# A change to a kernel

A Trainium2 kernel in Tile. Each change is traced through the code before it is run; then its result is given, and at the end why.

## The inputs

From the reference program:

~~~python
D_MODEL = 1024
BATCH = 1
SEQ = 1024
DEPTH = 1
CHUNK = 64
Q_BLOCK = 128
MIX = D_MODEL
W_LRU = MIX // 2
LRU_BLOCKS = 8
LRU_BW = W_LRU // LRU_BLOCKS
LRU_C = 8.0
CONV_A = 4
SB_HEADS = 4
SB_DH = MIX // 4 // SB_HEADS
SB_W = SB_HEADS * SB_DH
DF_HEADS = 4
DF_DV = MIX // 4 // DF_HEADS
DF_DQK = DF_DV // 2
DF_W = DF_HEADS * DF_DV
D_FF = ((8 * D_MODEL // 3 + 255) // 256) * 256
CONV_FF = 3
EPS = 1e-6
IN_SIZES = [W_LRU, W_LRU, SB_W, SB_W, SB_W, DF_W, DF_W, DF_W]
P_IN = sum(IN_SIZES)
kernel_name = 'hybrid_rglru_stickbreak_diffattn_convffn'
_drawn_inputs = setup_inputs
def setup_inputs(seed: int = 0) -> dict:
    key = jax.random.key(seed)
    ks = jax.random.split(key, 24)
    f32 = jnp.float32
    def nrm(k, shape, fan_in):
        return jax.random.normal(k, shape, f32) * (fan_in ** -0.5)
    def gain(k, shape):
        return 1.0 + 0.02 * jax.random.normal(k, shape, f32)
    def small(k, shape):
        return 0.01 * jax.random.normal(k, shape, f32)
    a_c = jax.random.uniform(ks[8], (DEPTH, W_LRU), f32, minval=0.9, maxval=0.999)
    a_base = a_c ** (1.0 / LRU_C)
    return {
        'x': jax.random.normal(ks[0], (BATCH, SEQ, D_MODEL), f32),
        'norm1_g': gain(ks[1], (DEPTH, D_MODEL)),
        'w_in': nrm(ks[2], (DEPTH, D_MODEL, P_IN), D_MODEL),
        'conv_a_w': nrm(ks[3], (DEPTH, CONV_A, W_LRU), CONV_A),
        'conv_a_b': small(ks[4], (DEPTH, W_LRU)),
        'w_rgate': nrm(ks[5], (DEPTH, LRU_BLOCKS, LRU_BW, LRU_BW), LRU_BW),
        'b_rgate': small(ks[6], (DEPTH, W_LRU)),
        'w_igate': nrm(ks[7], (DEPTH, LRU_BLOCKS, LRU_BW, LRU_BW), LRU_BW),
        'b_igate': small(ks[9], (DEPTH, W_LRU)),
        'lru_lambda': jnp.log(a_base) - jnp.log1p(-a_base),
        'lam_q1': 0.1 * jax.random.normal(ks[10], (DEPTH, DF_DQK), f32),
        'lam_k1': 0.1 * jax.random.normal(ks[11], (DEPTH, DF_DQK), f32),
        'lam_q2': 0.1 * jax.random.normal(ks[12], (DEPTH, DF_DQK), f32),
        'lam_k2': 0.1 * jax.random.normal(ks[13], (DEPTH, DF_DQK), f32),
        'subln_g': gain(ks[14], (DEPTH, DF_DV)),
        'w_out': nrm(ks[15], (DEPTH, MIX, D_MODEL), MIX),
        'norm2_g': gain(ks[16], (DEPTH, D_MODEL)),
        'w_ff_up': nrm(ks[17], (DEPTH, D_MODEL, 2 * D_FF), D_MODEL),
        'conv_ff_w': nrm(ks[18], (DEPTH, CONV_FF, 2 * D_FF), CONV_FF),
        'conv_ff_b': small(ks[19], (DEPTH, 2 * D_FF)),
        'w_ff_down': nrm(ks[20], (DEPTH, D_FF, D_MODEL), D_FF),
        'final_g': gain(ks[21], (D_MODEL,)),
    }
def setup_inputs(seed=0):
    import zlib
    import numpy as np
    out = dict(_drawn_inputs(seed))
    spreads = {}
    factors = {'norm1_g': 2.986,
     'b_rgate': 31.432,
     'b_igate': 30.299,
     'lam_q2': 200.0,
     'subln_g': 26.122,
     'norm2_g': 4.36,
     'conv_ff_b': 23.028,
     'final_g': 20.753,
     'conv_a_b': 3.01}
    for name, (base, spread) in spreads.items():
        noise = np.random.default_rng([zlib.crc32(name.encode()), seed]).standard_normal(out[name].shape)
        drawn = base * np.exp(spread * noise) if base else spread * noise
        out[name] = __import__('jax').numpy.asarray(drawn.astype(out[name].dtype))
    for name, factor in factors.items():
        out[name] = (out[name] * factor).astype(out[name].dtype)
    return out
~~~

## The kernel

This version passes the check below. Parts that the changes do not touch are left out, as marked.

~~~python
from contextlib import ExitStack
import concourse.bass as bass
import concourse.tile as tile
from concourse import bass_utils, mybir
from concourse.masks import make_identity
from concourse._compat import with_exitstack
F32 = mybir.dt.float32
F32R = mybir.dt.float32r
I32 = mybir.dt.int32
AF = mybir.ActivationFunctionType
ALU = mybir.AluOpType
PSUM = bass.MemoryType.PSUM
DRAM = bass.MemoryType.DRAM
P = 128
S = 1024
D = 1024
KT = D // P
HALF = 512
EPS = 1e-6
D_FF = 2816
NF = D_FF // P
LRU_C = 8.0
DF_SCALE = 32.0 ** -0.5
SB_SCALE = 64.0 ** -0.5
SLOPES = [2.0 ** (-2.0 * (h + 1)) for h in range(4)]
BIG = 1.0e30
LAM_INIT = 0.8 - 0.6 * 1.0
RSQRT_SEED = 0x5F3759DF
WARM = 14
WARM_T = 4
START = "n0 n1 t0 n2 t1 n3 t2 s1 t3 n4 s2 n5 t4 n6 t5 n7 s3 t6 t7".split()
VECTOR_HI = range(3, 23)
QUOTA = [5.0] * 32 + [4.0] * 16 + [4.8] * 10 + [0.0] * 6
CHORES = (1, 1, 2, 2, 2, 2, 2, 2)
P_COPY = "AAAAAAAA"
REST = (0, 1, 1, 1, 1, 9, 0, 0)
@with_exitstack
def hybrid_trunk(ctx: ExitStack, tc: tile.TileContext, x, norm1_g, w_in, conv_a_w, conv_a_b,
# ... lines 39 to 42 left out
    class Ordered:
        def __init__(self, engine):
            self.engine, self.before = engine, None
        def __getattr__(self, name):
            emit = getattr(self.engine, name)
            def call(*args, **kw):
                ins = emit(*args, **kw)
                if in_order[0]:
                    if self.before is not None:
                        tc.add_manual_dep(ins.ins, self.before.name,
                                          mybir.DependencyInfo(mybir.DependencyClass.NoSync,
                                                               mybir.DependencyReason.DATA),
                                          reason="written order")
                    self.before = ins.ins
                return ins
            return call
    V, A, T = Ordered(nc.vector), Ordered(nc.scalar), Ordered(nc.tensor)
    G = nc.gpsimd
    const = ctx.enter_context(tc.tile_pool(name="const", bufs=1))
    small = ctx.enter_context(tc.tile_pool(name="small", bufs=4))
    big = ctx.enter_context(tc.tile_pool(name="big", bufs=6))
    wst = ctx.enter_context(tc.tile_pool(name="wst", bufs=2))
    dram = ctx.enter_context(tc.tile_pool(name="dram", bufs=1, space=DRAM))
    ps2 = ctx.enter_context(tc.tile_pool(name="ps2", bufs=2, space=PSUM))
    bc = ExitStack()
    ps1 = bc.enter_context(tc.tile_pool(name="ps1", bufs=1, space=PSUM))
    table_use = [None]
    def act(*args, **kw):
        ins = A.activation(*args, **kw)
        if table_use[0] is not None:
            tc.add_manual_dep(ins.ins, table_use[0].name,
                              mybir.DependencyInfo(mybir.DependencyClass.NoSync, mybir.DependencyReason.DATA),
                              reason="table order")
        table_use[0] = ins.ins
    def b16(name, shape=(P, 8, HALF), dt=F32R):
        return big.tile(list(shape), dt, tag="b16", name=name)
    def two_banks(name):
        return ps2.tile([P, S], F32, tag="two", name=name)
    def bank_t(name):
        return ps1.tile([P, HALF], F32, tag="tp", name=name, bufs=3)
# ... lines 83 to 89 left out
    def add_cols(name, w2d, c0, dst=None):
        job_no[name] = len(jobs)
        jobs.append((name, w2d[:, c0:c0 + P].rearrange("(k p) c -> p k c", p=P), True, dst))
    def add_row(name, w2d, k, dst=None):
        job_no[name] = len(jobs)
        jobs.append((name, w2d[k * P:(k + 1) * P, :], False, dst))
    def load_to(n):
        while dma_done[0] < min(n, len(jobs)):
            name, src, cols, _ = jobs[dma_done[0]]
            shape = [P, 8, P] if cols else [P, D]
            if name in direct:
                raw = keep_dst["raw"](name)
            else:
                raw = wst.tile(shape, F32, tag="wraw", name=f"raw_{name}")
            nc.sync.dma_start(raw, src)
            raws[dma_done[0]] = raw
            dma_done[0] += 1
    def split_to(n):
        load_to(n)
        while split_done[0] < min(n, len(jobs)):
# ... lines 110 to 112 left out
            if dst is None:
                hi = wst.tile(shape, F32R, tag="whi", name=f"hi_{name}")
                lo = wst.tile(shape, F32R, tag="wlo", name=f"lo_{name}")
# ... lines 116 to 125 left out
    def weights(name):
        n = job_no[name]
        split_to(n + 1)
        load_to(n + 2)
        return parts.pop(name)
    def ahead(name, more=1):
        n = job_no[name]
        split_to(n + 1 + more)
        load_to(n + 3)
    FT = {}
# ... lines 136 to 143 left out
    def third():
        w = b16("third", (P, 2, 8, P))
        return w[:, 0], w[:, 1]
    for nm in first + later:
        add_cols(nm, w_in[0], FT[nm], third if nm == first[2] else None)
    STREAM = [6, 0, 1, 7, 4]
    KEEP = [2, 5, 3]
# ... lines 151 to 160 left out
    NH = NF // 2
    FO = [f for i in range(NH) for f in (i, i + NH)]
    ident = const.tile([P, P], F32, name="ident")
    make_identity(nc, ident)
    zero = const.tile([P, P], F32, name="zero")
    bones = const.tile([P, 2], F32, name="bones")
    pcol = const.tile([P, 32], F32, name="pcol")
    fcol = const.tile([P, 4 * 44], F32, name="fcol")
    gsub = const.tile([P, 1], F32, name="gsub")
    nlam = const.tile([P, 1], F32, name="nlam")
    spc = const.tile([P, 8], F32, name="spc")
    dfs = const.tile([P, 2], F32, name="dfs")
    eps = const.tile([P, 1], F32, name="eps")
    G.memset(eps, EPS)
    warm = const.tile([P, 1], F32, name="warm")
# ... lines 176 to 188 left out
    def rsqrt_start(xt, junk, scale):
        ss = small.tile([P, 1], F32, tag="ss", name="ss")
        A.activation(junk, xt, AF.Square, accum_out=ss)
        v = small.tile([P, 1], F32, tag="rv", name="rv")
        y = small.tile([P, 1], F32, tag="ry", name="ry")
        A.activation(y, ss, AF.Sqrt, scale=scale, bias=eps)
        V.tensor_scalar(v, ss, scale, EPS, ALU.mult, ALU.add)
        return v, y
    def rsqrt_end(v, y):
        q = small.tile([P, 1], F32, tag="rq", name="rq")
        V.reciprocal(y, y)
        V.scalar_tensor_tensor(q, y, y, v, ALU.mult, ALU.mult)
        V.tensor_scalar(q, q, -0.5, 1.5, ALU.mult, ALU.add)
        V.tensor_tensor(y, y, q, ALU.mult)
        return y
    def rsqrt_bits(ss, n, scale):
        v = small.tile([P, n], F32, tag="bv", name="bv", bufs=2)
        y = small.tile([P, n], F32, tag="by", name="by", bufs=2)
        q = small.tile([P, n], F32, tag="bq", name="bq", bufs=2)
# ... lines 208 to 216 left out
    def transpose_split(xg, hh, hl, t):
        q = (t % 4) * P
        for j in range(2):
            ps = bank_t(f"tp_{t}_{j}").rearrange("p (a b) -> p a b", a=4)
            for k in range(4):
                T.transpose(out=ps[:, k, :], in_=xg[:, (4 * j + k) * P:(4 * j + k + 1) * P], identity=ident)
            h = hh[:, 4 * j:4 * j + 4, q:q + P]
            A.copy(h, ps)
            V.tensor_tensor(hl[:, 4 * j:4 * j + 4, q:q + P], ps, h, ALU.subtract)
# ... lines 226 to 228 left out
    rec = rec_stack.enter_context(tc.tile_pool(name="rec", bufs=1))
    att = att_stack.enter_context(tc.tile_pool(name="att", bufs=1, side="right"))
    def at4(name):
        return att.tile([P, S + 8], F32, tag="at", name=name, bufs=7)
    def lr(name):
        return rec.tile([P, S + 8], F32, tag="lr", name=name, bufs=5)
    def c2(name, dt=F32R):
        return att.tile([P, HALF], dt, tag="c2", name=name, bufs=6)
    wm = ps1.tile([P, P], F32, tag="av", name="warm")
    for _ in range(WARM):
        T.matmul(wm[:, 0:P], lhsT=zero, rhs=zero, start=True, stop=True)
    gb1 = rec.tile([P, S], F32, tag="o", name="gb1", bufs=2)
    xts = []
    for t in range(8):
        if t < 4:
            xt = lr(f"x1_{t}")[:, 0:D]
        else:
            xt = att.tile([P, D], F32, tag="vt", name=f"x1_{t}", bufs=3) if t < 7 else at4(f"x1_{t}")[:, 0:D]
# ... lines 247 to 256 left out
    def mm3(ps, hi, lo, k, h, cs):
        T.matmul(ps, lhsT=hi[:, k, :], rhs=hTh[h][:, k, cs], start=(k == 0), stop=False)
        T.matmul(ps, lhsT=hi[:, k, :], rhs=hTl[h][:, k, cs], start=False, stop=False)
        T.matmul(ps, lhsT=lo[:, k, :], rhs=hTh[h][:, k, cs], start=False, stop=(k == KT - 1))
# ... lines 261 to 309 left out
    def setup_tab():
        tabi = at4("tabi")[:, 0:S].bitcast(I32)
        G.iota(tabi, pattern=[[-1, S]], base=896, channel_multiplier=1)
        V.tensor_copy(tab, tabi)
        V.scalar_tensor_tensor(tab, tab, -1.0, tab, ALU.mult, ALU.max)
        G.memset(tab[0:64, S - 64:S], BIG)
    qk = {}
    def keep_qk(key, scale):
        kind, slot, p = key[0], {"q": 0, "k": 2}[key[1]], int(key[2])
        def consume(h, ps):
            if (kind, p) not in qk:
                qk[kind, p] = b16(f"qk_{kind}{p}", (P, 4, S))
            cs = slice(h * HALF, (h + 1) * HALF)
            hi, lo = qk[kind, p][:, slot, cs], qk[kind, p][:, slot + 1, cs]
            if scale is None:
                A.copy(hi, ps)
                V.tensor_tensor(lo, ps, hi, ALU.subtract)
            else:
                A.activation(hi, ps, AF.Identity, scale=scale)
                V.scalar_tensor_tensor(lo, ps, scale, hi, ALU.mult, ALU.subtract)
        return consume
    vts = {}
    def values(key):
        def consume(h, ps):
            if h == 0:
                vts[key] = att.tile([P, 8, 2, 64], F32, tag="vt", name=f"v_{key}", bufs=3)
            sf = c2(f"vf_{key}_{h}", F32)
            A.copy(sf, ps)
            tp = bank_t(f"vp_{key}_{h}")
            for tb in range(4):
                T.transpose(out=tp[:, tb * P:(tb + 1) * P], in_=sf[:, tb * P:(tb + 1) * P], identity=ident)
            A.copy(vts[key][:, 4 * h:4 * h + 4, :, :], tp.rearrange("p (a b c) -> p a b c", a=4, b=2))
        return consume
# ... lines 343 to 345 left out
    def chore(n=1):
        for _ in range(n):
            if not chores:
                return
            if next(chores[0], "end") == "end":
                chores.pop(0)
# ... lines 352 to 367 left out
    def branch_y(c):
        def consume(h, ps):
            if h == 0:
                lru[c]["ya"] = lr(f"ya_{c}")
            A.copy(lru[c]["ya"][:, h * HALF:(h + 1) * HALF], ps)
            if h == 1:
                (chores if c < 3 else last_scan).append(recur_scan(c))
        return consume
    def recur_gates(c):
# ... lines 377 to 385 left out
        for nm in ("r", "i"):
            raw = st["w" + nm]
            gh = att.tile([P, P], F32R, tag="gw", name=f"gh{nm}_{c}", bufs=4)
            gl = att.tile([P, P], F32R, tag="gw", name=f"gl{nm}_{c}", bufs=4)
# ... lines 390 to 438 left out
    def store_mixed(kt, o, name, heads_apart=False):
        md = dram.tile([2, P, S], F32, name=f"m_{kt}")
# ... lines 441 to 466 left out
    def project(name):
        hi, lo = weights(name)
        for h in range(2):
            ps = bank_t(f"pj_{name}_{h}")
            for k in range(KT):
                mm3(ps, hi, lo, k, h, slice(0, HALF))
                if h == 0 and k == 5:
                    ahead(name)
                if k == KT - 1:
                    consumers[name](h, ps)
                yield
    def start_three(names, between):
        w = [parts.pop(nm) for nm in names]
        ps = [two_banks(f"pj_{nm}") for nm in names[:2]]
        for h in range(2):
            for i, nm in enumerate(names):
                bank = ps[i][:, h * HALF:(h + 1) * HALF] if i < 2 else bank_t(f"pj_{nm}_{h}")
                for k in range(KT):
                    mm3(bank, *w[i], k, h, slice(0, HALF))
                consumers[nm](h, bank)
                for fn in between.get((h, i), ()):
                    fn()
    done = set(first)
    def all_projections():
        for nm in later:
            yield from project(nm)
            done.add(nm)
    filler = all_projections()
    fed = [0]
    def fill_to(n):
        while fed[0] < n:
            fed[0] += 1
            next(filler, None)
    def need(*names):
        while not all(n in done for n in names):
            fed[0] += 1
            if next(filler, "end") == "end":
                return
# ... lines 505 to 522 left out
    def scores(kind, p, i, outs_, rows):
        W = P * (i + 1)
        t = qk[kind, p]
        for c0 in range(0, W, 512):
            n = max(256, min(512, W - c0))
            for m, (a, b) in enumerate(((0, 2), (0, 3), (1, 2))):
                for ps, r in outs_:
                    T.matmul(ps[:, c0:c0 + n], lhsT=t[r:r + rows, a, i * P:(i + 1) * P],
                             rhs=t[r:r + rows, b, c0:c0 + n], start=(m == 0), stop=(m == 2))
    sums = {}
    second = {}
    def part_a(kind, h, i, n):
        W = P * (i + 1)
        p, hh = h // 2, h % 2
        if kind == "d":
            mn = small.tile([P, 2], F32, tag="mn", name=f"mn_{h}_{i}")
            if (h % 2, i) == (0, 0):
                sums[h // 2] = small.tile([P, 16], F32, tag="s1", name=f"s1_{h // 2}", bufs=2)
            s1 = sums[h // 2][:, 8 * (h % 2) + i:8 * (h % 2) + i + 1]
            s2 = small.tile([P, 1], F32, tag="s2", name=f"s2_{h}_{i}")
            es = []
            pss = [two_banks(f"sd_{h}_{i}_{sub}") for sub in range(2)]
            scores(kind, p, i, [(ps, 64 * hh + 32 * sub) for sub, ps in enumerate(pss)], 32)
            for sub, ps in enumerate(pss):
                e = at4(f"e_{h}_{i}_{sub}")
                V.tensor_tensor_reduce(e[:, 0:W], ps[:, 0:W], tab[:, S - W:S], SLOPES[h], 3.0 * BIG,
# ... lines 549 to 571 left out
        held[n] = (gam, bet)
        yield
    def part_b(kind, h, i, held):
        W = P * (i + 1)
# ... lines 576 to 586 left out
    def weighted(ptiles, vt, hh, j, put, name, nh):
        av = ps1.tile([P, P], F32, tag="av", name=f"av_{name}")
        held = []
        def gather(c, pt):
            for b in (2, 3, 0, 1):
                kb, qi = 1 - b // 2, b % 2
                if c == j and b == 0:
                    continue
                T.matmul(av[64 * qi:64 * qi + 64, :], lhsT=vt[:, 2 * c + kb, hh, :], rhs=pt[:, b * P:(b + 1) * P],
                         start=(c == 0 and kb == 0), stop=(c == j and kb == qi))
# ... lines 597 to 617 left out
    def put_split(o, hh, j):
        def put(av):
            A.copy(o[:, 512 * hh + P * j:512 * hh + P * j + P], av)
        return put
    def put_plain(o, hh, j):
        def put(av):
            for qi in range(2):
                c0 = P * (2 * j + qi)
                (V.tensor_copy if (hh, j) == (1, 2) else A.copy)(o[64 * hh:64 * hh + 64, c0:c0 + P], av[64 * qi:64 * qi + 64, :])
        return put
    def sub_norm(p, o):
# ... lines 629 to 638 left out
        m2 = small.tile([P, 16], F32, tag="m2", name=f"m2_{p}", bufs=2)
# ... lines 640 to 659 left out
    tiles = [("d", h, i) for h in range(4) for i in range(8)]
# ... lines 661 to 665 left out
    def load_mixed():
        for g in range(4):
            mixed[g] = b16(f"mx{g}", (P, 8, 2, 256))
        for g in range(4):
            for kt in STREAM + KEEP[:-2]:
                if kt in mix_dram:
                    load_mixed_tile(g, kt)
                elif g == 0:
                    late.append(kt)
    def load_mixed_tile(g, kt):
        cs = slice(g * 256, (g + 1) * 256)
        nc.sync.dma_start(mixed[g][:, kt].bitcast(F32), mix_dram[kt][:, :, cs].rearrange("a p s -> p a s"))
# ... lines 678 to 692 left out
    held = {}
# ... lines 694 to 696 left out
    def drain(gen):
        for _ in gen:
            pass
    def tile_a(n):
        if n >= len(tiles):
            return
        kind, h, i = tiles[n]
        yield from part_a(kind, h, i, n)
    quota = 0.0
    drain(tile_a(0))
    for n, (kind, h, i) in enumerate(tiles):
# ... lines 708 to 738 left out
        for at, pc_ in enumerate(sched):
# ... lines 740 to 746 left out
        if i % 2 == 1:
# ... lines 748 to 751 left out
            if outs[kind, p] is None:
                outs[kind, p] = rec.tile([P, S], F32, tag="o", name=f"o_{kind}{p}", bufs=2)
# ... lines 754 to 767 left out
    ff = ctx.enter_context(tc.tile_pool(name="ff", bufs=1, side="right"))
    def x4(name, shape=(P, 8, P), dt=F32R):
        return ff.tile(list(shape), dt, tag="x4", name=name, bufs=6)
    def sc(name, shape=(P, 8, P), dt=F32):
        return ff.tile(list(shape), dt, tag="sc", name=name, bufs=2)
    def cv_t(name):
        return ff.tile([P, S], F32, tag="cv", name=name, bufs=2)
    def w2_t(i, name, shape=(P, D), dt=F32):
        return ff.tile(list(shape), dt, tag=f"w2{i}", name=name)
    def snap(tag, name, n=HALF):
        return ff.tile([P, n], F32, tag=tag, name=name)
# ... lines 779 to 784 left out
    def load_ff():
        nc.sync.dma_start(gb2, norm2_g.broadcast_to([P, D]))
        nc.sync.dma_start(frows[0], cfw[0:88])
        nc.sync.dma_start(frows[1][0:44], cfw[88:132])
        nc.sync.dma_start(frows[1][44:88], cfb)
    def setup_ff():
        for j in range(2):
            pf = bank_t(f"pf{j}")
            T.transpose(out=pf[:, 0:88], in_=frows[j], identity=ident[0:88, 0:88])
            V.tensor_copy(fcol[:, 88 * j:88 * j + 88], pf[:, 0:88])
    x2_dram = dram.tile([4, P, D], F32, name="x2_dram")
    qdram = [dram.tile([7, 2, P, HALF], F32, name=f"qd_{i}") for i in range((NH + 1) // 2)]
    hns = {}
    B = {}
    started = {}
    def norm2_add(t, ps):
        V.tensor_tensor(acc[t], acc[t], ps, ALU.add)
        ss = small.tile([P, 1], F32, tag="ss", name="ss")
        y = small.tile([P, 1], F32, tag="ry", name="ry")
        A.activation(ps, acc[t], AF.Square, accum_out=ss)
        A.activation(y, ss, AF.Sqrt, scale=1.0 / D, bias=eps)
        started[t] = (ss, y)
    def norm2_r(t):
        ss, y = started[t]
        v = small.tile([P, 1], F32, tag="rv", name="rv")
        V.tensor_scalar(v, ss, 1.0 / D, EPS, ALU.mult, ALU.add)
        started[t] = rsqrt_end(v, y)
    def norm2_x(t):
        hns[t] = cv_t(f"xg2_{t}")
        V.scalar_tensor_tensor(hns[t], acc[t], started.pop(t), gb2, ALU.mult, ALU.mult)
    def norm2_a(t, ps):
        V.tensor_tensor(acc[t], acc[t], ps, ALU.add)
        started[t] = rsqrt_start(acc[t], ps, 1.0 / D)
    def norm2_b(t):
        r = rsqrt_end(*started.pop(t))
        xg = cv_t(f"xg2_{t}")
        V.scalar_tensor_tensor(xg, acc[t], r, gb2, ALU.mult, ALU.mult)
        hns[t] = xg
        if t < 4:
            nc.sync.dma_start(x2_dram[t], acc[t])
    def norm2(t, ps):
        norm2_a(t, ps)
        norm2_b(t)
    def quarter(name):
        return b16(name, (P, 2, 4, HALF))
    def norm2_t(t):
        if t == 0:
            B["h"], B["l"] = b16("h2h"), b16("h2l")
        transpose_split(hns.pop(t), B["h"], B["l"], t)
    def banks_of(t):
        xg = hns.pop(t)
        res = []
        for j in range(2):
            ps = bank_t(f"tp_{t}_{j}").rearrange("p (a b) -> p a b", a=4)
            for k in range(4):
                T.transpose(out=ps[:, k, :], in_=xg[:, (4 * j + k) * P:(4 * j + k + 1) * P], identity=ident)
            res.append(ps)
        return res
    t12, t3f = {}, {}
    def sub(o, a, b):
        V.tensor_tensor(o, a, b, ALU.subtract)
    def tq(t):
        return slice((t % 4) * P, (t % 4 + 1) * P)
    def halves4(tile_):
        return tile_[:, 0], tile_[:, 1]
    def t12_tiles(t):
        if t == 4:
            B["T1"], B["22"], B["T2"] = quarter("T1"), quarter("B22"), quarter("T2")
            B["T4"] = fin.tile([P, 2, 4, HALF], F32R, tag="acc03", name="T4")
        if t == 5:
            t12[t] = (t12[4][0], snap("sb", "t2f_5").rearrange("p (a b) -> p a b", a=4))
        else:
            t12[t] = halves4(x4(f"t12_{t}", (P, 2, 4, P), F32) if t == 7 else sc(f"t12_{t}", (P, 2, 4, P)))
        if t % 2 == 0:
            t3f[t], t3f[t + 1] = halves4(sc(f"t3f_{t}", (P, 2, 4, P)) if t == 4
                                         else x4(f"t3f_{t}", (P, 2, 4, P), F32))
    def t3_b22(t, c22):
        q, b22 = tq(t), B["22"]
        sub(t3f[t], c22, t3f[t])
        sub(b22[:, 1, :, q], c22, b22[:, 0, :, q])
    def last_tokens(t):
        t12_tiles(t)
        q = tq(t)
        t1f, t2f = t12[t]
        b22, t1, t2 = B["22"], B["T1"], B["T2"]
        ps0, ps1 = banks_of(t)
        sub(t1f, ps0, B["h"][:, 0:4, q])
        A.copy(t3f[t], ps0)
        sub(t1f, t1f, B["l"][:, 0:4, q])
        A.copy(b22[:, 0, :, q], ps1)
        sub(t2f, ps1, t1f)
        A.copy(t1[:, 0, :, q], t1f)
        A.copy(t2[:, 0, :, q], t2f)
        t3_b22(t, ps1)
        sub(t1[:, 1, :, q], t1f, t1[:, 0, :, q])
        sub(t2[:, 1, :, q], t2f, t2[:, 0, :, q])
    c22s = {}
    def last_t1(t):
        t12_tiles(t)
        q, t1 = tq(t), B["T1"]
        ps0, ps1 = banks_of(t)
        if t == 6:
            c22s[6], c22s[7] = halves4(x4("c22", (P, 2, 4, P), F32))
        sub(t12[t][0], ps0, B["h"][:, 0:4, q])
        sub(t12[t][0], t12[t][0], B["l"][:, 0:4, q])
        A.copy(t1[:, 0, :, q], t12[t][0])
        A.copy(t3f[t], ps0)
        A.copy(c22s[t], ps1)
    def last_t1_low(t):
        sub(B["T1"][:, 1, :, tq(t)], t12[t][0], B["T1"][:, 0, :, tq(t)])
    def last_t2(ts_):
        for t in ts_:
            sub(t12[t][1], c22s[t], t12[t][0])
            A.copy(B["T2"][:, 0, :, tq(t)], t12[t][1])
        for t in ts_:
            sub(B["T2"][:, 1, :, tq(t)], t12[t][1], B["T2"][:, 0, :, tq(t)])
    def last_b22(t):
        A.copy(B["22"][:, 0, :, tq(t)], c22s[t])
        t3_b22(t, c22s[t])
    def t3_parts(t):
        if t == 4:
            B["T3"] = quarter("T3")
        q, t3 = tq(t), B["T3"]
        A.copy(t3[:, 0, :, q], t3f[t])
        sub(t3[:, 1, :, q], t3f[t], t3[:, 0, :, q])
    def t4_sum(t, eng):
        q, f = tq(t), t12[t][1]
        eng.tensor_tensor(f, f, B["h"][:, 4:8, q], ALU.subtract)
        eng.tensor_tensor(f, f, B["l"][:, 4:8, q], ALU.subtract)
    def t4_parts(t, eng):
        q, t4, f = tq(t), B["T4"], t12[t][1]
        A.copy(t4[:, 0, :, q], f)
        eng.tensor_tensor(t4[:, 1, :, q], f, t4[:, 0, :, q], ALU.subtract)
    rg, rv, wx, wy, wz, ww = {}, {}, {}, {}, {}, {}
    def load_cols(n, which, tile_):
        c0 = (FO[n] + (NF if which == "v" else 0)) * P
        nc.sync.dma_start(tile_, w_ff_up[0, :, c0:c0 + P].rearrange("(k p) c -> p k c", p=P))
        (rv if which == "v" else rg)[n] = tile_
    def raw_t(name):
        return wst.tile([P, 8, P], F32, tag="wraw", name=name)
    def load_pair(n):
        if n < NF:
            load_cols(n, "g", raw_t(f"rg_{n}"))
            load_cols(n, "v", sc(f"rv_{n}"))
    def split(hi, lo, raw):
        A.copy(hi, raw)
        sub(lo, raw, hi)
    def prep_x(n, part="hl"):
        if "h" in part:
            if n < 2:
                hi = wst.tile([P, 8, P], F32R, tag="whi", name=f"xh_{n}")
                lo = wst.tile([P, 8, P], F32R, tag="wlo", name=f"xl_{n}")
            else:
                hi, lo = x4(f"xh_{n}"), x4(f"xl_{n}")
            wx[n] = (hi, lo)
            A.copy(hi, rg[n])
        if "l" in part:
            sub(wx[n][1], rg[n], wx[n][0])
    def prep_w(n, part="hl"):
        if "h" in part:
            w = w2_t((n + 1) % 2, f"w_{n}", (P, 2, 4, P), F32R)
            ww[n] = (w[:, 0], w[:, 1])
            A.copy(w[:, 0], rv[n][:, 4:8])
        if "l" in part:
            sub(ww[n][1], rv[n][:, 4:8], ww[n][0])
    def prep_s(n, part="yz"):
        g, v = rg[n], rv[n]
        if "y" in part:
            V.tensor_tensor(v[:, 4:8], v[:, 0:4], v[:, 4:8], ALU.add)
            sub(v[:, 0:4], g[:, 0:4], v[:, 0:4])
        if "z" in part:
            sub(g[:, 0:4], v[:, 4:8], g[:, 0:4])
            sub(g[:, 4:8], g[:, 4:8], g[:, 0:4])
    def prep_yz(name, n):
        hi, lo = x4(f"{name}h_{n}"), x4(f"{name}l_{n}")
        one, two = (rv[n][:, 4:8], rg[n][:, 0:4]) if name == "y" else (rv[n][:, 0:4], rg[n][:, 4:8])
        A.copy(hi[:, 0:4], one)
        A.copy(hi[:, 4:8], two)
        sub(lo[:, 0:4], one, hi[:, 0:4])
        sub(lo[:, 4:8], two, hi[:, 4:8])
        (wy if name == "y" else wz)[n] = (hi, lo)
    def product(ps, w, k0, b, begin, skip=False, ks=range(4)):
        hi, lo = w
        bh, bl = b
        for k in ks:
            T.matmul(ps, lhsT=hi[:, k0 + k, :], rhs=bh(k), start=(begin and k == 0), stop=False,
                     skip_group_check=skip)
            T.matmul(ps, lhsT=hi[:, k0 + k, :], rhs=bl(k), start=False, stop=False, skip_group_check=skip)
            T.matmul(ps, lhsT=lo[:, k0 + k, :], rhs=bh(k), start=False, stop=(k == 3), skip_group_check=skip)
    def b_(name):
        if name in ("11", "21"):
            k0 = 0 if name == "11" else 4
            return (lambda k: B["h"][:, k0 + k, :]), (lambda k: B["l"][:, k0 + k, :])
        return (lambda k: B[name][:, 0, k, :]), (lambda k: B[name][:, 1, k, :])
    H0, H1 = slice(0, HALF), slice(HALF, S)
    ad, be, p1, u2, cg, cvl, ga, va = {}, {}, {}, {}, {}, {}, {}, {}
    def prod1(n, ks=range(4)):
        if n not in ad:
            ad[n] = two_banks(f"ad_{n}")
        product(ad[n][:, H0], wx[n], 0, b_("11"), True, ks=ks)
    def copy1(n):
        A.copy(ad[n][:, H1], ad[n][:, H0])
    def prod2(n):
        product(ad[n][:, H1], wx.pop(n), 4, b_("21"), False, True)
    def c11(n):
        cg[n] = wst.tile([P, S], F32, tag="whi", name=f"cg_{n}")
        A.copy(cg[n][:, H0], ad.pop(n)[:, H1])
    def tap0(name, c, f):
        cv = cv_t(name)
        A.activation(cv, c, AF.Identity, bias=ffb(f), scale=ffw(2, f))
        return cv
    def taps(cv, c, f):
        for k in (1, 0):
            d = 2 - k
            V.scalar_tensor_tensor(cv[:, d:], c[:, 0:S - d], ffw(k, f), cv[:, d:], ALU.mult, ALU.add)
    def gate_tap0(n):
        if n >= 0:
            ga[n] = tap0(f"ga_{n}", cg[n], FO[n])
    def gate_taps(n):
        if n >= 0:
            taps(ga[n], cg.pop(n), FO[n])
    def val_taps(n):
        if n >= 0:
            taps(va[n], cvl.pop(n), NF + FO[n])
    def silu(n):
        if n >= 0:
            A.activation(ga[n], ga[n], AF.Silu)
    gt = {}
    QN = ("11", "S1", "S2", "S4", "S3", "12", "22")
    def quart(name, i, n=1):
        if n == 1:
            return qdram[i // 2][QN.index(name), i % 2]
        return qdram[i // 2][QN.index(name)].rearrange("f p s -> p f s")
    def s3_sum(i):
        if i >= 0:
            g0 = gt[2 * i]
            sub(g0[:, H1], g0[:, H0], g0[:, H1])
            nc.sync.dma_start(quart("S3", i), g0[:, H1])
    def s_sums(i):
        if i >= 0:
            g0, g1 = gt.pop(2 * i), gt.pop(2 * i + 1)
            sub(g1[:, H1], g1[:, H1], g0[:, H1])
            nc.sync.dma_start(quart("S2", i), g1[:, H1])
            V.tensor_tensor(g0[:, H0], g0[:, H0], g1[:, H1], ALU.add)
            nc.sync.dma_start(quart("S1", i), g0[:, H0])
            sub(g1[:, H0], g1[:, H0], g1[:, H1])
            nc.sync.dma_start(quart("S4", i), g1[:, H0])
    def gated(n):
        if n >= 0:
            i = n // 2
            g = wst.tile([P, S], F32, tag="wlo" if n % 2 else "whi", name=f"g_{n}")
            V.tensor_tensor(g, va.pop(n), ga.pop(n), ALU.mult)
            gt[n] = g
            if n % 2 == 0:
                nc.sync.dma_start(quart("11", i), g[:, H0])
            else:
                nc.sync.dma_start(quart("12", i), g[:, H0])
                nc.sync.dma_start(quart("22", i), g[:, H1])
    def bank_s(i, name):
        return psd.tile([P, HALF], F32, tag=f"s{(i + 3) % 4}", name=name, bufs=1)
    u3, pb, pe = {}, {}, {}
    def prod5(n):
        pb[n] = bank_s(2 * n, f"b_{n}")
        product(pb[n], wy[n], 0, b_("T1"), True)
    def prod6(n):
        product(ad[n][:, H0], wy.pop(n), 4, b_("T2"), False, True)
    def prod4(n):
        pe[n] = bank_s(2 * n + 1, f"e_{n}")
        product(pe[n], ww.pop(n), 0, b_("T4"), True)
    def prod7(n):
        product(ad[n][:, H0], wz[n], 0, b_("T3"), False, True)
    def prod3(n):
        product(pb[n], wz[n], 4, b_("22"), False, True)
        if n < NF - 1:
            wz.pop(n)
    def copy2(n):
        u2[n] = snap("sb", f"u2_{n}")
        A.copy(u2[n], ad[n][:, H0])
    def copy3(n):
        u3[n] = snap("sa", f"u3_{n}")
        A.copy(u3[n], ad[n][:, H0])
    def c22_c21(n, beside=lambda: None, behind=lambda: None):
        cvl[n] = wst.tile([P, S], F32, tag="wlo", name=f"cv_{n}")
        va[n] = cv_t(f"va_{n}")
        V.tensor_tensor(cvl[n][:, H1], u3[n], u5 if n == NF - 1 else pb[n], ALU.add)
        beside()
        V.tensor_tensor(cvl[n][:, H0], u3.pop(n), pe.pop(n), ALU.subtract)
        for h in (H1, H0):
            A.activation(va[n][:, h], cvl[n][:, h], AF.Identity, bias=ffb(NF + FO[n]), scale=ffw(2, NF + FO[n]))
        behind()
    def c12(n):
        V.tensor_tensor(cg[n][:, H1], u2.pop(n), pb[n], ALU.add)
    u5 = None
    def frame(n, nxt):
        nonlocal u5
        if n >= 2:
            prod1(n)
        c11(n - 1)
        if n > 0:
            c22_c21(n - 1, lambda: prep_w(n + 1, "h") if 0 < n < NF - 1 else None,
                    lambda: prep_w(n + 1, "l") if 0 < n < NF - 1 else None)
            if n % 2 == 0:
                s3_sum(n // 2 - 1)
            val_taps(n - 1)
        if n >= 2:
            copy1(n)
        if n == 1:
            prod5(n)
        if n > 0:
            prod3(n - 1)
            c12(n - 1)
            prep_yz("z", n)
        load_pair(n + 2)
        if n > 0:
            gate_tap0(n - 1)
        if n >= 2:
            prod2(n)
        nxt(0)
        if n > 0:
            gate_taps(n - 1)
        if n != 1:
            prod5(n)
        nxt(1)
        if n % 2 == 1:
            s_sums((n - 3) // 2)
        if n == NF - 1:
            u5 = x4("u5", (P, HALF), F32)
            A.copy(u5, pb[n])
        prod6(n)
        copy2(n)
        if n > 0:
            silu(n - 1)
        nxt(2)
        if n == NF - 1:
            prod3(n)
        prod4(n)
        if n > 0:
            gated(n - 1)
        nxt(3)
        prod7(n)
        copy3(n)
    def operands(n):
        def step(i):
            if i == 0:
                if n >= 2:
                    prep_x(n, "h")
                if n < 2:
                    prep_w(n, "h")
            elif i == 1:
                if n >= 2:
                    prep_x(n, "l")
                if n < 2:
                    prep_w(n, "l")
                prep_s(n)
            else:
                prep_yz("y", n)
        return step
    def out_mm(ps, t, kt, hi, lo, begin, end):
        m = mixed[t // 2][:, kt]
        tsl = slice((t % 2) * P, (t % 2 + 1) * P)
        for n in range(2):
            ns = slice(n * HALF, (n + 1) * HALF)
            T.matmul(ps[:, ns], lhsT=m[:, 0, tsl], rhs=hi[:, ns], start=begin, stop=False)
            T.matmul(ps[:, ns], lhsT=m[:, 0, tsl], rhs=lo[:, ns], start=False, stop=False)
            T.matmul(ps[:, ns], lhsT=m[:, 1, tsl], rhs=hi[:, ns], start=False, stop=end)
    NS = len(STREAM)
    for grp in range(4):
        toks = (2 * grp, 2 * grp + 1)
        pss = {t: two_banks(f"oc_{t}") for t in toks}
        for ki, kt in enumerate(STREAM + (KEEP if grp == 0 else [])):
            nm = f"wo{grp}_{kt}"
            hi, lo = weights(nm)
            ahead(nm)
            if kt in KEEP:
                kept[kt] = (hi, lo)
            for t in toks:
                out_mm(pss[t], t, kt, hi, lo, ki == 0, ki == 7)
            if grp == 0:
                chore(REST[ki])
                if ki == 7:
                    rec_stack.close()
                    fin = ctx.enter_context(tc.tile_pool(name="fin", bufs=1))
                    acc03 = fin.tile([P, 4, D], F32, tag="acc03", name="acc03")
                    acc += [acc03[:, t, :] for t in range(4)]
                    acc += [fin.tile([P, D], F32, name=f"acc_{t}") for t in range(4, 8)]
            if ki == (7 if grp == 0 else 1):
                for t in toks:
                    nc.sync.dma_start(acc[t], x[0, t * P:(t + 1) * P, :])
                if grp == 0:
                    load_ff()
            if ki == 2 and grp == 1:
                setup_ff()
            if ki == 3 and grp in (1, 2):
                for t in (2 * grp - 2, 2 * grp - 1):
                    norm2_t(t)
            if grp == 3:
                if ki == 1:
                    in_order[0] = True
                    load_cols(1, "g", w2_t(1, "rg_1a"))
                if ki == 2:
                    load_cols(0, "g", raw_t("rg_0"))
                    load_cols(0, "v", raw_t("rv_0"))
                    ahead(f"wo3_{STREAM[3]}", 0)
                    last_tokens(4)
                if ki == 3:
                    ahead(f"wo3_{STREAM[4]}", 0)
                    t4_sum(4, V)
                    last_tokens(5)
                if ki == 4:
                    t4_parts(4, V)
                    prep_x(1)
                    prep_x(0)
                    t4_sum(5, V)
                    t4_parts(5, V)
        if grp == 0:
            for t in toks:
                norm2(t, pss[t])
            continue
        for t in toks:
            for i, kt in enumerate(KEEP):
                out_mm(pss[t], t, kt, *kept[kt], False, i == len(KEEP) - 1)
            if grp == 3 and t == 6:
                prep_w(0)
                norm2_add(t, pss[t])
                prep_s(0, "y")
                norm2_r(t)
            elif grp == 3:
                norm2_add(t, pss[t])
            else:
                norm2(t, pss[t])
    norm2_x(6)
    prod1(0)
    prep_s(0, "z")
    norm2_r(7)
    norm2_x(7)
    copy1(0)
    last_t1(6)
    prod1(1)
    last_t1_low(6)
    prep_yz("y", 0)
    prod2(0)
    copy1(1)
    last_t1(7)
    last_t1_low(7)
    load_pair(1)
    load_pair(2)
    bc.close()
    psd = ctx.enter_context(tc.tile_pool(name="psd", bufs=1, space=PSUM))
    for i in range(4):
        psd.tile([P, HALF], F32, tag=f"s{i}", name=f"s{i}", bufs=1)
    prod5(0)
    last_t2((6, 7))
    prod6(0)
    copy2(0)
    for t in (6, 7):
        t4_sum(t, V)
    for t in (6, 7):
        t4_parts(t, V)
    prod4(0)
    for t in (6, 7):
        last_b22(t)
    prep_yz("z", 0)
    for t in range(4, 8):
        t3_parts(t)
    prod2(1)
    prep_w(1)
    prep_s(1)
    prod7(0)
    copy3(0)
    prep_yz("y", 1)
    for n in range(1, NF - 1):
        frame(n, operands(n + 1))
    dw = {}
    PRODS = (("11", "a"), ("S1", "b"), ("S2", "b"), ("S4", "c"), ("S3", "a"), ("12", "d"), ("22", "d"))
    STEPS = [(k, j) for k in range(7) for j in range(6)]
    def dw_at(which, j):
        f = 2 * j + (0 if which in "ab" else 12)
        if f // 4 not in dw:
            dw[f // 4] = b16(f"dw_{f // 4}", (P, 4, D), F32)
        cols = H0 if which in "ad" else H1
        return dw[f // 4][:, f % 4:f % 4 + (1 if j == 5 else 2), cols]
    def load_b(which, j):
        r0 = (2 * j + (0 if which in "ab" else NH)) * P
        n = 1 if j == 5 else 2
        nc.sync.dma_start(dw_at(which, j), w_ff_down[0, r0:r0 + n * P, H0 if which in "ad" else H1]
                          .rearrange("(f p) s -> p f s", p=P))
    LOAD_B = [("a", j) for j in range(6)] + [("b", j) for j in range(6)] + [("c", j) for j in range(6)]
    LOAD_B += [("d", j) for j in range(6)]
    b_done = [0]
    a_done = [0]
    araw = {}
    A_TAGS = ["wraw", "wraw"]
    def load_b_to(n):
        while b_done[0] < min(n, len(LOAD_B)):
            load_b(*LOAD_B[b_done[0]])
            b_done[0] += 1
    def load_a_to(n):
        while a_done[0] < min(n, len(STEPS)):
            s_ = a_done[0]
            k, j = STEPS[s_]
            tag = A_TAGS[s_] if s_ < len(A_TAGS) else ("wlo", "whi")[s_ % 2]
            if j == 5:
                araw[s_] = wst.tile([P, 1, HALF], F32, tag=tag, name=f"ar_{s_}")
                nc.sync.dma_start(araw[s_][:, 0], quart(PRODS[k][0], 2 * j))
            else:
                sh = (P, 2, HALF)
                araw[s_] = w2_t(1, "ar_3", sh) if s_ == 3 else wst.tile(list(sh), F32, tag=tag, name=f"ar_{s_}")
                nc.sync.dma_start(araw[s_], quart(PRODS[k][0], 2 * j, 2))
            a_done[0] += 1
    aops, bops = {}, {}
    def b_tiles(s_):
        sh = (P, 2, HALF)
        if s_ == 0:
            return sc("bh_0", sh, F32R), w2_t(1, "bl_0", sh, F32R)
        if s_ == 1:
            return sc("bh_1", sh, F32R), w2_t(0, "bl_1", sh, F32R)
        turn = (s_ - s_ // 6 - 2) % 3
        if turn == 1:
            return sc(f"bh_{s_}", sh, F32R), sc(f"bl_{s_}", sh, F32R)
        pool, tag = (wst, "wraw") if turn == 0 else (ff, "cv")
        return tuple(pool.tile(list(sh), F32R, tag=tag, name=f"b{c}_{s_}", bufs=2) for c in "hl")
    def prep(s_, part="ab"):
        if s_ >= len(STEPS):
            return
        k, j = STEPS[s_]
        which = PRODS[k][1]
        if "b" in part:
            q = dw_at(which, j)
            if k == 1:
                sub(q, q, dw_at("a", j))
            elif k == 2:
                sub(q, dw_at("c", j), q)
            elif k == 4:
                sub(q, dw_at("b", j), q)
        if "a" in part:
            load_a_to(s_ + 1)
            raw = araw.pop(s_)
            if j == 5:
                both = w2_t(1, f"a_{s_}", (P, 2, HALF), F32R)
                hi, lo = both[:, 0:1], both[:, 1:2]
            else:
                hi, lo = x4(f"ah_{s_}", (P, 2, HALF)), x4(f"al_{s_}", (P, 2, HALF))
            split(hi, lo, raw)
            aops[s_] = (hi, lo)
        if "b" in part:
            raw = dw_at(which, j)
            if j == 5:
                hi, lo = (ff.tile([P, 1, HALF], F32R, tag=tag, name=f"b_{s_}{tag}") for tag in ("sa", "sb"))
            else:
                hi, lo = b_tiles(s_)
            split(hi, lo, raw)
            if k == 5:
                sub(raw, dw_at("b", j), raw)
            bops[s_] = (hi, lo)
    pu = {}
    pv = []
    def bank_of(k, t):
        if k in (1, 3, 5):
            if not pv:
                pv.extend((two_banks("v_0"), two_banks("v_1")))
            return pv[t // 2][:, (t % 2) * HALF:(t % 2 + 1) * HALF]
        if t not in pu:
            pu[t] = psd.tile([P, HALF], F32, tag=f"s{(3, 0, 1, 2)[t]}", name=f"u_{t}", bufs=1)
        return pu[t]
    def down_mm(s_, t):
        k, j = STEPS[s_]
        (ah, al), (bh, bl) = aops[s_], bops[s_]
        ts_ = slice(t * P, (t + 1) * P)
        ps = bank_of(k, t)
        fresh = k in (0, 1, 5, 6)
        nf = 1 if j == 5 else 2
        for q in range(nf):
            end = j == 5 and q == nf - 1
            T.matmul(ps, lhsT=ah[:, q, ts_], rhs=bh[:, q, :], start=(fresh and j == 0 and q == 0), stop=False,
                     skip_group_check=not fresh)
            T.matmul(ps, lhsT=ah[:, q, ts_], rhs=bl[:, q, :], start=False, stop=False, skip_group_check=not fresh)
            T.matmul(ps, lhsT=al[:, q, ts_], rhs=bh[:, q, :], start=False, stop=end, skip_group_check=not fresh)
    def step_mm(s_):
        for t in range(4):
            down_mm(s_, t)
    def add_to(t, cs, ps, op=ALU.add):
        V.tensor_tensor(acc[t][:, cs], acc[t][:, cs], ps, op)
    GOES = ([(0, H0)], [(4, H1)], [(0, H1)], [(0, H1)], [(4, H0), (4, H1)], [(0, H0)])
    todo = []
    def flush(k):
        for t in range(4):
            for t0, cs in GOES[k]:
                todo.append(lambda t=t, t0=t0, cs=cs: add_to(t0 + t, cs, bank_of(k, t)))
            if k in (3, 4):
                todo.append(lambda t=t: right_half(GOES[k][0][0] + t))
            if k == 5:
                todo.append(lambda t=t: left_a(t))
                if t > 0:
                    todo.append(lambda t=t: left_b(t - 1))
        if k == 5:
            todo.append(lambda: left_b(3))
    def o_view(t):
        i = 12 + 2 * t if t < 4 else 2 * (t - 4)
        return dw[i // 4][:, i % 4:i % 4 + 2, H1 if t < 4 else H0]
    ssr, left = {}, {}
    def right_half(t):
        ssr[t] = small.tile([P, 1], F32, tag="sr", name=f"sr_{t}", bufs=8)
        o = o_view(t)[:, 1]
        A.activation(o, acc[t][:, H1], AF.Square, accum_out=ssr[t])
        V.tensor_scalar(ssr[t], ssr[t], 1.0 / D, EPS, ALU.mult, ALU.add)
        V.tensor_tensor(o, acc[t][:, H1], gfin[:, H1], ALU.mult)
    def left_a(t):
        sl = small.tile([P, 1], F32, tag="sl", name=f"sl_{t}")
        v = small.tile([P, 1], F32, tag="rv", name="rv")
        y = small.tile([P, 1], F32, tag="ry", name="ry")
        A.activation(o_view(t)[:, 0], acc[t][:, H0], AF.Square, accum_out=sl)
        A.activation(y, sl, AF.Sqrt, scale=1.0 / D, bias=ssr[t])
        left[t] = (sl, v, y)
    def left_b(t):
        o = o_view(t)
        sl, v, y = left.pop(t)
        V.tensor_scalar(v, sl, 1.0 / D, ssr[t], ALU.mult, ALU.add)
        r = rsqrt_end(v, y)
        A.activation(o[:, 1], o[:, 1], AF.Identity, scale=r)
        V.scalar_tensor_tensor(o[:, 0], acc[t][:, H0], r, gfin[:, H0], ALU.mult, ALU.mult)
        nc.sync.dma_start(out[0, t * P:(t + 1) * P, H1], o[:, 1])
        nc.sync.dma_start(out[0, t * P:(t + 1) * P, H0], o[:, 0])
    def final_left(t):
        add_to(t, H0, bank_of(6, t - 4), ALU.subtract)
        left_a(t)
        left_b(t)
    last = NF - 1
    def start_down(i):
        if i == 0:
            load_a_to(1)
            load_b_to(1)
            load_a_to(2)
            load_b_to(4)
        elif i == 2:
            prep(0, "a")
        elif i == 3:
            prep(0, "b")
            prep(1, "a")
    frame(last, start_down)
    acc03 = fin.tile([P, 4, D], F32, tag="acc03", name="acc03b")
    for t in range(4):
        acc[t] = acc03[:, t, :]
    load_a_to(3)
    load_b_to(6)
    c11(last)
    c22_c21(last)
    c12(last)
    prep(1, "b")
    step_mm(0)
    gate_tap0(last)
    prep(2)
    val_taps(last)
    step_mm(1)
    gate_taps(last)
    for t in range(4):
        nc.sync.dma_start(acc[t], x2_dram[t])
    prep(3)
    silu(last)
# ... lines 1443 to 1468 left out
_INS = ['x', 'norm1_g', 'w_in', 'conv_a_w', 'conv_a_b', 'w_rgate', 'b_rgate', 'w_igate', 'b_igate',
        'lru_lambda', 'lam_q1', 'lam_k1', 'lam_q2', 'lam_k2', 'subln_g', 'w_out', 'norm2_g',
        'w_ff_up', 'conv_ff_w', 'conv_ff_b', 'w_ff_down', 'final_g']
_OUTS = [((1, 1024, 1024), 'float32')]
def kernel(**inputs):
# ... lines 1474 to 1480 left out
    for name in _INS:
        a = _np.ascontiguousarray(inputs[name])
        arrays[f"in_{name}_dram"] = a
        args.append(nc.dram_tensor(f"in_{name}_dram", a.shape, _mybir.dt.from_np(a.dtype), kind="ExternalInput").ap())
    for i, (shape, dtype) in enumerate(_OUTS):
        dt = _mybir.dt.from_np(_np.dtype(dtype))
        args.append(nc.dram_tensor(f"out_{i}_dram", shape, dt, kind="ExternalOutput").ap())
# ... lines 1488 to 1492 left out
~~~

## The check

Each version is built for the chip and then run in the instruction-level simulator with its race detector on. The run must end, and the outputs must be finite and agree with the reference within bounds. A version can fail by a data race, a semaphore race, a deadlock, NaN or inf, wrong values, a read of memory that it has not written, or a refusal by the build. The simulator fills memory that was never written with NaN and refuses most reads of bytes that still belong to an earlier tile. Tile gives a tile its slot at its first write; tiles of one tag take their slots in the order in which the code first writes them, while other ready work may be reordered; a deadlock over slots is found when the kernel is built.

## Change 1, to the kernel above

~~~diff
--- before.py
+++ after.py
@@ -1191,11 +1191,8 @@
                     t4_sum(4, V)
                     last_tokens(5)
                 if ki == 4:
+                    prep_x(0)
                     t4_parts(4, V)
-                    prep_x(1)
-                    prep_x(0)
-                    t4_sum(5, V)
-                    t4_parts(5, V)
         if grp == 0:
             for t in toks:
                 norm2(t, pss[t])
@@ -1204,8 +1201,8 @@
             for i, kt in enumerate(KEEP):
                 out_mm(pss[t], t, kt, *kept[kt], False, i == len(KEEP) - 1)
             if grp == 3 and t == 6:
+                norm2_add(t, pss[t])
                 prep_w(0)
-                norm2_add(t, pss[t])
                 prep_s(0, "y")
                 norm2_r(t)
             elif grp == 3:
@@ -1214,13 +1211,14 @@
                 norm2(t, pss[t])
     norm2_x(6)
     prod1(0)
-    prep_s(0, "z")
+    prep_x(1)
     norm2_r(7)
     norm2_x(7)
     copy1(0)
     last_t1(6)
     prod1(1)
     last_t1_low(6)
+    prep_s(0, "z")
     prep_yz("y", 0)
     prod2(0)
     copy1(1)
@@ -1236,9 +1234,9 @@
     last_t2((6, 7))
     prod6(0)
     copy2(0)
-    for t in (6, 7):
+    for t in (5, 6, 7):
         t4_sum(t, V)
-    for t in (6, 7):
+    for t in (5, 6, 7):
         t4_parts(t, V)
     prod4(0)
     for t in (6, 7):
~~~

### Trace

1. The diff, hunk by hunk.
 - Group 3, `ki == 4`: `prep_x(0)` now precedes `t4_parts(4, V)`. `prep_x(1)`, `t4_sum(5, V)` and `t4_parts(5, V)` leave. Among the tags touched: `whi`, `wlo`, `w21` (raw `rg_1a`), `sb` (`t2f_5`), `acc03` (`T4`).
 - Group 3, `t == 6`: `norm2_add(t, pss[t])` precedes `prep_w(0)`. Tag `w21` (`w_0`).
 - After `prod1(0)`: `prep_x(1)` replaces `prep_s(0, "z")`.
 - After `last_t1_low(6)`: `prep_s(0, "z")` is added. Tiles `rg_0`, `rv_0`.
 - After `copy2(0)`: both t4 loops run over `(5, 6, 7)`. Tiles `t2f_5`, `T4`.

2. `prep_x(0)` before `t4_parts(4, V)`. It allocates `xh_0` and `xl_0` in `whi`/`wlo`, both pools with `bufs=2`. Before it these tags hold the hi/lo parts of `wo3` for STREAM[3] and STREAM[4]. Does it wait on something later? The STREAM[3] tile is last read by `out_mm` at `ki == 3`, already emitted, so its slot comes free. `xh_1` would then take the STREAM[4] slot, last read by `out_mm` at `ki == 4`, also already emitted. No cycle from `whi`/`wlo`.

3. Who holds `w21` when `prep_w(0)` writes? At `ki == 1`, `load_cols(1, "g", w2_t(1, "rg_1a"))` fills a tile of tag `w21`. `w2_t` gives no `bufs`, and the pool is `tc.tile_pool(name="ff", bufs=1, side="right")`, so the tag has one slot. `prep_w(0)` calls `w2_t((n + 1) % 2, ...)`; with n = 0 that is `w2_t(1, "w_0")`, 2·4·512·4 bytes = 16 KiB per partition as F32R against 4 KiB for the default shape; the slot is sized to its largest tile, so the size is no objection.
 Correction: the shape is (P, 2, 4, P), so 2·4·128·4 = 4 KiB; the conclusion about size stands.

4. Is `rg_1a` finished by then? Its readers are in `prep_x(1)`: `A.copy(hi, rg[n])` and `sub(wx[n][1], rg[n], wx[n][0])`. Formerly `prep_x(1)` ran at `ki == 4`, before `prep_w(0)`. Now it runs after `norm2_x(6)` and `prod1(0)`, later than `prep_w(0)` at `t == 6`. So `A.copy(w[:, 0], rv[n][:, 4:8])` needs a slot that is freed only after the later `A.copy(hi, rg[1])` and its subtraction.

5. Could the scheduler hoist `prep_x(1)` ahead? `in_order[0] = True` is set at `ki == 1` of group 3, and `Ordered.call` then adds a manual dependence from each ScalarE instruction to the one before, "written order". Hence the `xh_1` copy depends on the `w_0` copy, and the `w_0` copy waits for the release of `rg_1a`, which depends on the `xh_1` copy. The cycle is closed on every schedule.

6. `t2f_5`. `t12[5]` is `(t12[4][0], snap("sb", "t2f_5")...)`; `snap` is also single-slot. `copy2(0)` does `u2[n] = snap("sb", f"u2_{n}")` then `A.copy(u2[n], ad[n][:, H0])`. Now `t4_sum(5)` and `t4_parts(5)` come after `copy2(0)`. `t4_parts(5)` reads `t2f_5` with `A.copy(t4[:, 0, :, q], f)`, after the `u2_0` copy in ScalarE order, while `u2_0` waits for `t2f_5` to be released. This is a second cycle of the same form, met later.

7. `prep_s(0, "z")` moved. It writes `rg_0` halves from `rv_0`; the readers are in `prep_yz("y", 0)`, which takes `rg[n][:, 0:4]`, and this follows immediately. `prod1(0)` reads only `wx[0]`, copied earlier. The order closes it.

8. `prod1(1)` needs `wx[1]`. `prep_x(1)` is before it in the text, so the name exists and the operands are written. `load_pair(1)` rebinds `rg[1]` only afterwards, so `prep_x(1)` still sees `rg_1a`.

9. `T4` columns for t = 5: `prod4(0)` reads all of `B["T4"]`, and the loop over `(5, 6, 7)` stands before it, with 4 written at `ki == 4`. All four quarters have a writer in the text; no unwritten read arises.

10. `norm2_add` before `prep_w(0)`: it touches `acc[6]`, `pss[6]` and small tiles. `prep_s(0, "y")` overwrites `rv[0][:, 4:8]`, but still after `prep_w(0)` reads it. Harmless by itself.

11. Weighing. Two single-slot cycles are present: `w21` between `w_0` and `rg_1a`, and `sb` between `u2_0` and `t2f_5`. Both are certain because the written-order edges forbid reordering, and the first is met at `prep_w(0)`. The slot is never handed over early, so neither a data race nor a stale read comes first. The forecast is a deadlock over slots, found while the kernel is built.

Verdict before the run: it deadlocks (chance of passing: 2 in 100).

### Result

The version deadlocked.

~~~text
DeadlockException: Deadlock detected!
Tile rg_1_5194 (needed by I-5195, InstDMACopy from kernel.py::921) is waiting for a slot of tag 'wraw' of pool 'wst' (bufs=2); all of that tag's slots are held by rg_0_4948, rv_0_4950.
Tile acc03b_8421 (needed by I-8506, InstDMACopy from kernel.py::1438) is waiting for a slot of tag 'acc03' of pool 'fin' (bufs=1); all of that tag's slots are held by T4_4955.
Tile w_0_5060 (needed by I-5061, InstTensorCopy from kernel.py::49) is waiting for a slot of tag 'w21' of pool 'ff' (bufs=1); all of that tag's slots are held by rg_1a_4928.
If the tiles on a line above must be live at the same time, raise bufs= for their tag or give some of them another tag.
  line 1486, in kernel: with _tile.TileContext(nc) as tc:
~~~

## Trying a fix

Steps 3 to 5 found it: `w_0_5060` waits for the only `w21` slot, held by `rg_1a_4928`; the `wraw` and `acc03` lines follow. `prep_w(0)` and its dependent `prep_s(0, "y")` must follow `prep_x(1)`. Step 6 needs `copy2(0)` behind `t4_parts(5, V)`; both late moves stay.

~~~diff
--- before.py
+++ after.py
@@ -1203,6 +1203,4 @@
             if grp == 3 and t == 6:
                 norm2_add(t, pss[t])
-                prep_w(0)
-                prep_s(0, "y")
                 norm2_r(t)
             elif grp == 3:
@@ -1213,4 +1211,6 @@
     prod1(0)
     prep_x(1)
+    prep_w(0)
+    prep_s(0, "y")
     norm2_r(7)
     norm2_x(7)
@@ -1234,9 +1234,9 @@
     last_t2((6, 7))
     prod6(0)
-    copy2(0)
     for t in (5, 6, 7):
         t4_sum(t, V)
     for t in (5, 6, 7):
         t4_parts(t, V)
+    copy2(0)
     prod4(0)
     for t in (6, 7):
~~~

Each single slot now has its old tile's last reads written before the new tile's first write. `prep_w(0)` still reads `rv_0` before `prep_s(0, "y")` overwrites it, and `copy2(0)` still precedes `prod7(0)`, which adds into the same half bank. No tile is added, and `prod4(0)` still finds `w_0` and all of `T4` written. The remaining risk is a cycle through a tag used in a left-out line; that looks small. Chance of passing: 90 in 100.

The patched version passed the check.

The run confirms that the three hunks together build and pass; the patched version was not run on a chip. No run tested the `copy2(0)` hunk alone. The patch cures the fault. It gives up the early place of `prep_w(0)` and `prep_s(0, "y")`, now behind `prod1(0)`, and puts `copy2(0)` behind the t4 loops. One wording is false: "the same half bank" is 512·4 = 2048 bytes, one whole bank.

## Why change 1 failed

The deciding rule comes from the code's single-slot tags and its written-order edges: where the first write of a single-slot tag's next tile is on a chained engine, the old tile's uses on that engine have to be written before it. Before the change, `prep_x(1)` at `ki == 4` stood ahead of `prep_w(0)`, and `t4_parts(5, V)` stood ahead of `copy2(0)`; that placement protected both tags.

On a chip. The build stops while the instructions are being ordered, so no program exists and nothing reaches a chip.

The trace in hindsight. The forecast was right. Steps 3 to 5 decided it. Step 7 is false in "`prod1(0)` reads only `wx[0]`": it also reads `B["h"]` and `B["l"]` through `b_("11")`; neither is `rg_0` or `rv_0`, so its closure holds. Step 7 also leaves out a reader: `prep_yz("z", 0)` later reads `rg[n][:, 4:8]`, which `prep_s(0, "z")` writes; it still comes after that write. Step 2 calls `whi` and `wlo` "both pools"; they are two tags of the one pool `wst`, with `bufs=2` for each tag, so its conclusion stands. The `w21` pair is settled by the message. The `sb` cycle of step 6 is not in the message, likely because `u2_0` stood behind the blocked copy; that fault alone was not run. The patched version lacks it, since both t4 loops over `(5, 6, 7)` precede `copy2(0)`. No deciding step rested on left-out lines.

To carry over. When a change moves a tile's last use, or the first write of the tile that takes over its slot, check that neither order edges nor data dependences make that use wait for that write.
